# A change to a kernel

A Trainium2 kernel in Tile. Each change is traced through the code before it is run; then its result is given, and at the end why.

## The inputs

From the reference program:

~~~python
D_MODEL = 1024
BATCH = 1
SEQ = 1024
DEPTH = 1
GRID_W = 64
CTX_LEN = 256
N_MOD = 6
MLSTM_HEADS = 4
MLSTM_DQK = 128
MLSTM_DV = 256
MLSTM_CHUNK = 64
CONV_K = 5
DIFF_HEADS = 8
DIFF_HEAD_DIM = 64
Q_BLOCK = 128
ROPE_BASE = 10000.0
ROPE_AXIS_DIM = DIFF_HEAD_DIM // 2
ROPE_FREQS = ROPE_AXIS_DIM // 2
FFN_HIDDEN = -(-8 * D_MODEL // (3 * 256)) * 256
M_QK_W = MLSTM_HEADS * MLSTM_DQK
M_V_W = MLSTM_HEADS * MLSTM_DV
M_GATES = 4 * MLSTM_HEADS
DA_W = DIFF_HEADS * 2 * DIFF_HEAD_DIM
IN_SIZES = (M_QK_W, M_QK_W, M_V_W, M_V_W, M_GATES, DA_W, DA_W, DA_W, D_MODEL, D_MODEL)
IN_WIDTH = sum(IN_SIZES)
IN_SPLIT_POINTS = tuple(int(s) for s in np.cumsum(IN_SIZES)[:-1])
kernel_name = 'hybrid_mlstm_diffattn_dit_block'
_drawn_inputs = setup_inputs
def setup_inputs(seed: int = 0) -> dict:
    key = jax.random.key(seed)
    ks = jax.random.split(key, 32)
    def nrm(k, shape, s):
        return jax.random.normal(k, shape, jnp.float32) * s
    fg_base = jnp.linspace(3.0, 6.0, MLSTM_HEADS, dtype=jnp.float32)[None, :]
    b_gate = jnp.concatenate([
        nrm(ks[9], (DEPTH, MLSTM_HEADS), 0.1),
        fg_base + nrm(ks[10], (DEPTH, MLSTM_HEADS), 0.1),
        nrm(ks[11], (DEPTH, MLSTM_HEADS), 0.1),
        fg_base + nrm(ks[12], (DEPTH, MLSTM_HEADS), 0.1)], axis=-1)
    return {
        'x': nrm(ks[0], (BATCH, SEQ, D_MODEL), 1.0),
        'c': nrm(ks[1], (BATCH, D_MODEL), 1.0),
        'ctx': nrm(ks[2], (BATCH, CTX_LEN, D_MODEL), 1.0),
        'c_ctx': nrm(ks[3], (D_MODEL,), 1.0),
        'w_mod': nrm(ks[4], (DEPTH, D_MODEL, N_MOD * D_MODEL), D_MODEL ** -0.5),
        'b_mod': nrm(ks[5], (DEPTH, N_MOD * D_MODEL), 0.02),
        'norm1': 1.0 + nrm(ks[6], (DEPTH, D_MODEL), 0.02),
        'norm2': 1.0 + nrm(ks[7], (DEPTH, D_MODEL), 0.02),
        'w_in': nrm(ks[8], (DEPTH, D_MODEL, IN_WIDTH), D_MODEL ** -0.5),
        'b_gate': b_gate,
        'conv_w': nrm(ks[13], (DEPTH, CONV_K, 2 * M_QK_W), CONV_K ** -0.5),
        'conv_b': nrm(ks[14], (DEPTH, 2 * M_QK_W), 0.02),
        'mlstm_norm': 1.0 + nrm(ks[15], (DEPTH, M_V_W), 0.02),
        'q_norm': 1.0 + nrm(ks[16], (DEPTH, DIFF_HEAD_DIM), 0.02),
        'k_norm': 1.0 + nrm(ks[17], (DEPTH, DIFF_HEAD_DIM), 0.02),
        'lam_vecs': nrm(ks[18], (DEPTH, 4, DIFF_HEAD_DIM), 0.1),
        'diff_norm': 1.0 + nrm(ks[19], (DEPTH, 2 * DIFF_HEAD_DIM), 0.02),
        'w_branch_a': nrm(ks[20], (DEPTH, M_V_W, D_MODEL), M_V_W ** -0.5),
        'w_branch_b': nrm(ks[21], (DEPTH, DA_W, D_MODEL), DA_W ** -0.5),
        'w_out': nrm(ks[22], (DEPTH, D_MODEL, D_MODEL), D_MODEL ** -0.5),
        'w_ffn_in': nrm(ks[23], (DEPTH, D_MODEL, 2 * FFN_HIDDEN), D_MODEL ** -0.5),
        'w_ffn_out': nrm(ks[24], (DEPTH, FFN_HIDDEN, D_MODEL), FFN_HIDDEN ** -0.5),
    }
def setup_inputs(seed=0):
    import zlib
    import numpy as np
    out = dict(_drawn_inputs(seed))
    spreads = {}
    factors = {'norm1': 8.0,
     'norm2': 11.518,
     'conv_b': 200.0,
     'mlstm_norm': 94.022,
     'q_norm': 8.0,
     'k_norm': 8.0,
     'diff_norm': 80.003}
    for name, (base, spread) in spreads.items():
        noise = np.random.default_rng([zlib.crc32(name.encode()), seed]).standard_normal(out[name].shape)
        drawn = base * np.exp(spread * noise) if base else spread * noise
        out[name] = jnp.asarray(drawn.astype(out[name].dtype))
    for name, factor in factors.items():
        out[name] = (out[name] * factor).astype(out[name].dtype)
    return out
~~~

## The kernel

This version passes the check below. Parts that the changes do not touch are left out, as marked.

~~~python
# ... lines 1 to 3 stand in the diff
import concourse.bass as bass
import concourse.tile as tile
from concourse import mybir
F32 = mybir.dt.float32
F32R = mybir.dt.float32r
AF = mybir.ActivationFunctionType
ALU = mybir.AluOpType
AX = mybir.AxisListType
PSUM = bass.MemoryType.PSUM
DRAM = bass.MemoryType.DRAM
P = 128
D = 1024
S = 1024
CT = 256
KK = D // P
NT = S // P
NCT = CT // P
TOK = S + CT
NCH = TOK // P
MH = 4
DK = 128
DV = 256
CONV = 5
AH = 8
HD = 64
KEYS = TOK
HID = 2816
NHID = HID // P
# ... lines 32 to 46 stand in the diff
        r = raw.tile([P, width], F32, name="wr", tag=f"wr{width}")
        nc.sync.dma_start(r, src)
        hi = wp.tile([P, width], F32R, name="wh", tag=f"wh{width}")
        lo = wp.tile([P, width], F32R, name="wl", tag=f"wl{width}")
        nc.gpsimd.tensor_scalar(out=hi, in0=r, scalar1=1.0, scalar2=1.0, op0=ALU.mult, op1=ALU.mult)
        nc.vector.tensor_tensor(out=lo, in0=r, in1=hi.bitcast(F32), op=ALU.subtract)
        return hi, lo
    def dump(self, name, ap, sl=None):
        if name in self.dbg:
            d = self.dbg[name]
            self.nc.sync.dma_start(d if sl is None else d[sl], ap)
    def constants(self, st):
        nc, a = self.nc, self.a
        c = self.cst = self.pool(st, "cst")
        self.ident = c.tile([P, P], F32, name="ident")
        nc.sync.dma_start(self.ident, a["k_ident"])
# ... lines 63 to 77 left out
    def mod_tile(self, wp, ps, t, pieces=4):
        nc = self.nc
        R = ps.tile([P, 512], F32, name="modR", tag="modR")
        w = wp.tile([P, KK, 512], F32, name="wm", tag="wm")
        for i in range(pieces):
            k = KK // pieces
            nc.sync.dma_start(w[:, i * k:(i + 1) * k, :], self.a["w_mod"][t][:, i * k:(i + 1) * k, :])
        for kk in range(KK):
            g = kk % 4
            nc.tensor.matmul(R[32 * g:32 * g + 32, :], self.cpad[:, kk, :], w[:, kk, :],
                             start=(kk < 4), stop=(kk >= 4), skip_group_check=True)
        rs = wp.tile([P, 512], F32, name="modRs", tag="modRs")
        nc.scalar.copy(rs, R)
        return rs
    def mod_columns(self, ps, rs, t):
        nc = self.nc
        pc = ps.tile([P, 4, 2], F32, name="modC", tag="modC")
        for m in range(4):
            nc.tensor.matmul(pc[:, m, :], rs[:, m * P:(m + 1) * P], self.sel, start=True, stop=True)
        nc.vector.tensor_tensor(out=self.mod[:, 4 * t:4 * t + 4, :], in0=pc,
                                in1=self.cols[:, 4 * t:4 * t + 4].unsqueeze(2).to_broadcast([P, 4, 2]), op=ALU.add)
    def rstd_of(self, pool, ssq, n, count, scale=1.0):
        nc = self.nc
        v = pool.tile([P, n], F32, name="rsv", tag=f"rsv{n}")
        nc.gpsimd.tensor_scalar(out=v, in0=ssq, scalar1=1.0 / count, scalar2=EPS, op0=ALU.mult, op1=ALU.add)
        r = pool.tile([P, n], F32, name="rsr", tag=f"rsr{n}")
        nc.gpsimd.tensor_tensor(out=r, in0=v, in1=self.phalf[:, :n], op=ALU.pow)
        return r
    def phase_norm1(self):
        nc, a = self.nc, self.a
        with ExitStack() as st:
            p = self.pool(st, "n1", side="right", bufs=2)
            raw = self.pool(st, "n1raw", side="right", bufs=1)
            ps = self.pool(st, "n1ps", space=PSUM, bufs=2)
            groups = [("c", 0, 2), ("x", 0, 4), ("x", 4, 4)]
            xr = []
            for gi, (src, t0, n) in enumerate(groups):
                for t in range(t0, t0 + n):
                    x = raw.tile([P, D], F32, name="xr", tag="xr", bufs=10)
# ... lines 117 to 125 stand in the diff
                xs = []
                for t in range(n):
                    x = xr[i]
                    i += 1
                    junk = p.tile([P, D], F32, name="junk", tag="junk")
                    ssq = p.tile([P, 1], F32, name="ssq", tag="ssq")
                    nc.scalar.activation(junk, x, AF.Square, accum_out=ssq)
                    r = self.rstd_of(p, ssq, 1, D)
                    nc.vector.tensor_scalar(out=x, in0=x, scalar1=r, scalar2=None, op0=ALU.mult)
                    xs.append(x)
                xt = raw.tile([P, KK, n * P], F32, name="xt", tag=f"xt{gi}")
                xts.append(xt)
                for kk in range(KK):
                    pt = ps.tile([P, n * P], F32, name="pt", tag="pt")
                    for t in range(n):
                        nc.tensor.transpose(pt[:, t * P:(t + 1) * P], xs[t][:, kk * P:(kk + 1) * P], self.ident)
                    nc.scalar.copy(xt[:, kk, :], pt)
            for r in range(2):
                nc.vector.scalar_tensor_tensor(out=self.gn[:, :, r], in0=self.mod[:, 8:16, r], scalar=1.0,
                                               in1=self.cols[:, 48:56], op0=ALU.add, op1=ALU.mult)
            for gi, (src, t0, n) in enumerate(groups):
                r = 1 if src == "c" else 0
                hi_t, lo_t = (self.CH, self.CL) if src == "c" else (self.XH, self.XL)
                for kk in range(KK):
                    xt = xts[gi][:, kk, :]
                    hi = hi_t[:, kk, t0 * P:(t0 + n) * P]
                    lo = lo_t[:, kk, t0 * P:(t0 + n) * P]
                    nc.vector.tensor_scalar(out=xt, in0=xt, scalar1=self.gn[:, kk, r:r + 1],
                                            scalar2=self.mod[:, kk, r:r + 1], op0=ALU.mult, op1=ALU.add)
                    nc.scalar.copy(hi, xt)
                    nc.vector.tensor_tensor(out=lo, in0=xt, in1=hi.bitcast(F32), op=ALU.subtract)
# ... lines 157 to 165 left out
    def xpairs(self, t0, n, ctx=False):
        h, l = (self.CH, self.CL) if ctx else (self.XH, self.XL)
        return [(h[:, kk, t0:t0 + n], l[:, kk, t0:t0 + n]) for kk in range(KK)]
    def gates(self, wpools, ps, rows_out):
        nc, a, tc = self.nc, self.a, self.tc
        AT, ET = self.AT, self.ET
        with ExitStack() as st:
            p = self.pool(st, "gt", side="left")
            wh, wl = self.split_w(wpools, "g", a["w_g"], 1024)
            whv, wlv = wh.rearrange("p (k m) -> p k m", k=KK), wl.rearrange("p (k m) -> p k m", k=KK)
# ... lines 176 to 203 left out
            av = ig.rearrange("p (c s) -> p c s", c=NCH)
# ... lines 205 to 245 left out
            for c in range(NCH):
                pt = ps.tile([P, P], F32, name="gpt", tag="tr")
# ... lines 248 to 252 left out
    def qk_conv(self, wpools, ps, work, h, which, out):
        nc, a = self.nc, self.a
        ci = which * MH + h
        wh, wl = self.split_w(wpools, "qk", a["w_qk"][h, which], 1024)
        whv, wlv = wh.rearrange("p (k m) -> p k m", k=KK), wl.rearrange("p (k m) -> p k m", k=KK)
        wpair = [(whv[:, kk, :], wlv[:, kk, :]) for kk in range(KK)]
        for T, ctx, dest in out:
# ... lines 260 to 275 left out
    def phase_mlstm(self, hA_d):
        nc, a = self.nc, self.a
        with ExitStack() as st:
# ... lines 279 to 290 left out
            raw = self.pool(st, "mraw", side="right", bufs=2)
# ... lines 292 to 295 left out
            qk = self.pool(st, "mqk", side="right", bufs=2)
# ... lines 297 to 305 left out
    def proj256(self, wpools, src):
        out = []
        for half in range(2):
            wh, wl = self.split_w(wpools, "v", src[half], 1024)
# ... lines 310 to 312 left out
    def mlstm_head(self, wpools, ps, wk, vp, j, h, qT, kT, rows, mn, maskd, hA_d):
# ... lines 314 to 317 left out
        order = [0, 1, 2, 9, 3, 8, 4, 7, 5, 6]
# ... lines 319 to 334 left out
        for s in range(NCH):
            for d in range(2):
# ... lines 337 to 369 left out
                if s < NCH - 1:
                    pk = ps.tile([P, P], F32, name="pk", tag="tr")
                    nc.tensor.transpose(pk, kT[:, tok], self.ident)
                    kw = j.tile([P, P], F32, name="kw", tag=f"kw{d}")
# ... lines 374 to 383 left out
    def mlstm_out(self, ps, wk, j, h, t, wo, hs, mn, hA_d):
        nc = self.nc
        po = ps.tile([P, DV], F32, name="po", tag="pj")
        self.mm3(po, self.xpairs(t * P, P), wo)
        so = j.tile([P, DV], F32, name="so", tag="so")
        nc.scalar.activation(so, po, AF.Tanh, scale=0.5)
        nc.vector.tensor_scalar(out=so, in0=so, scalar1=0.5, scalar2=0.5, op0=ALU.mult, op1=ALU.add)
        nc.vector.tensor_tensor(out=so, in0=so, in1=mn[:, h * DV:(h + 1) * DV], op=ALU.mult)
        jk = j.tile([P, DV], F32, name="jk", tag="jk")
        ssq = j.tile([P, 1], F32, name="ssqh", tag="ssqh")
        nc.scalar.activation(jk, hs[:, t, :], AF.Square, accum_out=ssq)
        r = self.rstd_of(j, ssq, 1, DV)
        nc.vector.scalar_tensor_tensor(out=so, in0=hs[:, t, :], scalar=r, in1=so, op0=ALU.mult, op1=ALU.mult)
        pt = ps.tile([P, 2, P], F32, name="pht", tag="tr")
        for m in range(2):
            nc.tensor.transpose(pt[:, m, :], so[:, m * P:(m + 1) * P], self.ident)
        stg = j.tile([P, 2, P], F32, name="stg", tag="stg")
        nc.scalar.copy(stg, pt)
        nc.sync.dma_start(hA_d[2 * h:2 * h + 2, :, t * P:(t + 1) * P].rearrange("m p s -> p m s"), stg)
    def phase_attn(self, hB_d):
        nc, a = self.nc, self.a
        with ExitStack() as st:
            c = self.pool(st, "ac", side="right")
            C2 = c.tile([P, NT, 2, HD], F32, name="C2")
            S2 = c.tile([P, NT, 2, HD], F32, name="S2")
            kg = c.tile([P, HD], F32, name="kg")
            dn = c.tile([P, 1], F32, name="dn")
            nlam = c.tile([P, 1], F32, name="nlam")
            nc.sync.dma_start(dn, a["diff_norm"])
            nc.vector.tensor_scalar(out=dn, in0=dn, scalar1=1.0 - LAM_INIT, scalar2=None, op0=ALU.mult)
            nc.sync.dma_start(kg, a["qkn"][1, 0].partition_broadcast(P))
            with ExitStack() as st2:
                t = self.pool(st2, "at", side="right")
                gq = t.tile([P, 2, 2, HD], F32, name="gq")
                nc.sync.dma_start(gq.rearrange("p a b f -> p (a b f)"),
                                  a["qkn"].rearrange("a b f -> (a b f)").partition_broadcast(P))
                cs = t.tile([P, NT, 2, HD], F32, name="cs")
                nc.sync.dma_start(cs, a["k_rope"])
                for w in range(2):
                    for (dst, ai) in ((C2, 0), (S2, 1)):
                        nc.gpsimd.tensor_tensor(out=dst[:, :, w, :], in0=cs[:, :, ai, :],
                                                in1=gq[:, w, ai, :].unsqueeze(1).to_broadcast([P, NT, HD]), op=ALU.mult)
                lv = t.tile([P, 4, HD], F32, name="lv")
                nc.sync.dma_start(lv.rearrange("p a f -> p (a f)"),
                                  a["lam_vecs"].rearrange("a f -> (a f)").partition_broadcast(P))
                pr = t.tile([P, 2, HD], F32, name="lpr")
                nc.vector.tensor_tensor(out=pr, in0=lv[:, 0:4:2, :], in1=lv[:, 1:4:2, :], op=ALU.mult)
                l2 = t.tile([P, 2], F32, name="l2")
                nc.vector.reduce_sum(l2, pr, axis=AX.X)
                nc.scalar.activation(l2, l2, AF.Exp)
# ... lines 434 to 467 stand in the diff
            wh, wl = self.split_w(wpools, "da", self.a["w_da"][h, i], 768)
            whv, wlv = wh.rearrange("p (k m) -> p k m", k=2), wl.rearrange("p (k m) -> p k m", k=2)
            w += [(whv[:, kk, :], wlv[:, kk, :]) for kk in range(2)]
        hd["w"] = w
    def attn_proj(self, ps, j, hd, t):
        nc = self.nc
        ctx = t >= NT
        n = 256 if ctx else 384
        o = 384 - n
        pp = ps.tile([P, 384], F32, name="pp", tag="pp")
        w = [(wh[:, o:384], wl[:, o:384]) for wh, wl in hd["w"]]
        self.mm3(pp[:, o:384], self.xpairs((t - NT if ctx else t) * P, P, ctx), w)
        V = hd["V"]
# ... lines 481 to 593 stand in the diff
            raw = self.pool(st, "graw", side="right", bufs=2)
            wp = self.pool(st, "gw", side="right", bufs=3)
            ps = self.pool(st, "gps", space=PSUM, bufs=4)
            j = self.pool(st, "gj", side="right", bufs=2)
            xst = self.xst
            def load_h(pool, src, key):
                out = []
                for kk in range(KK):
                    r = raw.tile([P, S], F32, name="hraw", tag="wr1024")
                    nc.sync.dma_start(r, src[kk])
                    hi = pool.tile([P, S], F32R, name="hh", tag=f"hh{kk}")
                    lo = pool.tile([P, S], F32R, name="hl", tag=f"hl{kk}")
                    nc.scalar.copy(hi, r)
                    nc.vector.tensor_tensor(out=lo, in0=r, in1=hi.bitcast(F32), op=ALU.subtract)
                    out.append((hi, lo))
# ... lines 609 to 614 left out
            def weights(src):
                wh, wl = self.split_w((raw, wp), "m", src, 1024)
                whv, wlv = wh.rearrange("p (k m) -> p k m", k=KK), wl.rearrange("p (k m) -> p k m", k=KK)
                return [(whv[:, kk, :], wlv[:, kk, :]) for kk in range(KK)]
            xm = [(self.XH[:, kk, :], self.XL[:, kk, :]) for kk in range(KK)]
            def sig(dst, p):
                nc.scalar.activation(dst, p, AF.Tanh, scale=0.5)
                nc.gpsimd.tensor_scalar(out=dst, in0=dst, scalar1=0.5, scalar2=0.5, op0=ALU.mult, op1=ALU.add)
            with ExitStack() as st2:
                hp = self.pool(st2, "hA", side="left")
# ... lines 625 to 636 left out
            sgp = self.pool(st, "gsg", side="right", bufs=1)
# ... lines 638 to 656 left out
    def phase_mod2(self):
        nc, a = self.nc, self.a
        with ExitStack() as st:
# ... lines 660 to 663 left out
            for gi, t in ((0, 4), (0, 5), (1, 10), (1, 11)):
                rs = self.mod_tile(p, ps, t)
# ... lines 666 to 673 left out
    def phase_out(self, y, x1, XH2, XL2):
        nc, a = self.nc, self.a
        with ExitStack() as st:
            raw = self.pool(st, "oraw", side="right", bufs=1)
# ... lines 678 to 683 left out
            for half in range(2):
                w = []
                for i in range(4):
                    wh, wl = self.split_w((raw, wp), "o", a["w_out"][half, i], 1024)
# ... lines 688 to 690 left out
                for t in range(NT):
# ... lines 692 to 697 left out
                    po = ps.tile([P, 512], F32, name="poo", tag="poo")
# ... lines 699 to 702 left out
                    if half == 1:
                        jk = j.tile([P, D], F32, name="n2s", tag="n2s", bufs=1)
# ... lines 705 to 708 left out
                        for k4 in range(2):
                            pt = ps.tile([P, 4, P], F32, name="pt2", tag="pt2")
                            xt = j.tile([P, 4, P], F32, name="xt2", tag="xt2")
                            for k in range(4):
                                kk = k4 * 4 + k
                                nc.tensor.transpose(pt[:, k, :], jk[:, kk * P:(kk + 1) * P], self.ident)
                            for k in range(4):
                                kk = k4 * 4 + k
                                nc.vector.tensor_scalar(out=xt[:, k, :], in0=pt[:, k, :], scalar1=self.gn[:, kk, 2:3],
                                                        scalar2=self.mod[:, 24 + kk, 0:1], op0=ALU.mult, op1=ALU.add)
                            hi = XH2[:, 4 * k4:4 * k4 + 4, ts]
# ... lines 720 to 722 left out
    def phase_ffn(self, x1, XH2, XL2, out):
        nc, a = self.nc, self.a
        parts = [4, 4, 4, 4, 3, 3]
        with ExitStack() as st:
            raw = self.pool(st, "fraw", side="right", bufs=2)
            wp = self.pool(st, "fw", side="right", bufs=3)
            wo = self.pool(st, "fwo", side="right", bufs=4)
            ps = self.pool(st, "fps", space=PSUM, bufs=2)
            j = self.pool(st, "fj", side="right", bufs=2)
            up = self.pool(st, "fu", side="right", bufs=4)
            gp = self.pool(st, "fg", side="right", bufs=1)
            g2 = gp.tile([P, D], F32, name="g2")
            nc.sync.dma_start(g2, self.g_d[1])
            xm = [(XH2[:, kk, :], XL2[:, kk, :]) for kk in range(KK)]
            h0 = 0
            for pi, np_ in enumerate(parts):
                us, ws = [], []
                for i in range(np_):
                    hid = h0 + i
                    wpair = []
                    for ab in range(2):
                        wh, wl = self.split_w((raw, wp), "fi", a["w_fi"][hid, ab], 1024)
                        whv, wlv = wh.rearrange("p (k m) -> p k m", k=KK), wl.rearrange("p (k m) -> p k m", k=KK)
                        wpair.append([(whv[:, kk, :], wlv[:, kk, :]) for kk in range(KK)])
# ... lines 747 to 749 left out
                    for t0 in (0, 512):
# ... lines 751 to 754 left out
                        sas.append(sa)
                    for ti, t0 in enumerate((0, 512)):
# ... lines 757 to 760 left out
                        nc.scalar.copy(uh[:, t0:t0 + 512], sa)
                        nc.vector.tensor_tensor(out=ul[:, t0:t0 + 512], in0=sa, in1=uh[:, t0:t0 + 512].bitcast(F32),
                                                op=ALU.subtract)
                    us.append((uh, ul))
                    ws.append(self.split_w((raw, wo), "fo", a["w_fo"][hid], 1024))
                for t in range(NT):
                    ts = slice(t * P, (t + 1) * P)
                    for half in range(2):
                        hs = slice(half * 512, half * 512 + 512)
                        po = ps.tile([P, 512], F32, name="pfo", tag="pfo")
                        self.mm3(po, [(u[:, ts], l[:, ts]) for u, l in us], [(h[:, hs], l[:, hs]) for h, l in ws])
                        gy = j.tile([P, 512], F32, name="fgy", tag="fgy")
                        nc.vector.tensor_tensor(out=gy, in0=po, in1=g2[:, hs], op=ALU.mult)
                        nc.gpsimd.tensor_tensor(out=x1[:, t, hs], in0=x1[:, t, hs], in1=gy, op=ALU.add)
                    if pi == len(parts) - 1:
                        nc.sync.dma_start(out[ts, :], x1[:, t, :])
                h0 += np_
# ... lines 778 to 783 stand in the diff
            hB_d = dr.tile([AH, P, S], F32, name="hB_d")
            self.g_d = dr.tile([2, P, D], F32, name="g_d")
            self.xst = ExitStack()
            xp = self.pool(self.xst, "xn", side="left")
            self.XH = xp.tile([P, KK, S], F32R, name="XH")
            self.XL = xp.tile([P, KK, S], F32R, name="XL")
            cst2 = ExitStack()
            cp = self.pool(cst2, "cn", side="left")
            self.CH = cp.tile([P, KK, CT], F32R, name="CH")
            self.CL = cp.tile([P, KK, CT], F32R, name="CL")
            self.phase_norm1()
            self.dump("xh", self.XH.bitcast(F32))
# ... lines 796 to 803 left out
            self.phase_attn(hB_d)
            if upto == "attn":
                self.copy_dram("hB", hB_d); cst2.close(); self.xst.close(); return
# ... lines 807 to 809 left out
            yp = self.pool(yst, "y", side="right")
            y = yp.tile([P, KK, S], F32, name="y")
            self.phase_merge(hA_d, hB_d, y)
            self.dump("yT", y)
            x1p = self.pool(st, "x1", side="left")
            x1 = x1p.tile([P, NT, D], F32, name="x1")
            x2p = self.pool(st, "xn2", side="left")
# ... lines 817 to 824 left out
def rope_constants():
    rows = S // 64
    row = np.repeat(np.arange(rows, dtype=np.float32), 64)
    col = np.tile(np.arange(64, dtype=np.float32), rows)
    inv = np.float32(10000.0) ** (-np.arange(16, dtype=np.float32) / np.float32(16))
    ang = np.concatenate([row[:, None] * inv, col[:, None] * inv], axis=-1).astype(np.float32)
    cos, sin = np.cos(ang).astype(np.float32), np.sin(ang).astype(np.float32)
    t = np.zeros((S, 2, HD), np.float32)
# ... lines 833 to 844 left out
def arrange(inputs):
    f = {k: np.asarray(v) for k, v in inputs.items()}
    w_in = f["w_in"][0]
    cuts = np.cumsum([512, 512, 1024, 1024, 16, 1024, 1024, 1024, 1024, 1024])
# ... lines 849 to 866 left out
    A["convw"] = np.concatenate([f["conv_w"][0].T.reshape(8, P, CONV), f["conv_b"][0].reshape(8, P, 1)],
                                axis=2).transpose(1, 0, 2)
# ... lines 869 to 894 left out
def kernel(**inputs):
# ... lines 896 to 899 left out
    aps = {}
    for n, v in arrays.items():
        aps[n] = nc.dram_tensor(n, v.shape, mybir.dt.from_np(v.dtype), kind="ExternalInput").ap()
    aps["out"] = nc.dram_tensor("out", (S, D), F32, kind="ExternalOutput").ap()
# ... lines 904 to 907 left out
~~~

## The check

Each version is built for the chip and then run in the instruction-level simulator with its race detector on. The run must end, and the outputs must be finite and agree with the reference within bounds. A version can fail by a data race, a semaphore race, a deadlock, NaN or inf, wrong values, a read of memory that it has not written, or a refusal by the build. The simulator fills memory that was never written with NaN and refuses most reads of bytes that still belong to an earlier tile. Tile gives a tile its slot at its first write; tiles of one tag take their slots in the order in which the code first writes them, while other ready work may be reordered; a deadlock over slots is found when the kernel is built. The race detector takes semaphore waits and drains, with what follows from them, as order. Queue order serves between TensorE's matmuls and transposes, except in the row-tile case below; on another engine it does not order a compute instruction's write after an earlier compute instruction's read, whatever the distance. It also counts as data races, when nothing orders them, two engines on one PSUM bank and 32-partition quadrant, reads included; two matmuls from different row tiles of one tiling mode into one bank and quadrant; and two Pool instructions in which different Q7 cores both read or both write the same 16 partitions, the cores being counted from each operand's start partition. A wait on an engine's compute instruction covers its earlier compute instructions. Most reads of SBUF or PSUM bytes last written under another tensor's name are refused, padding included.

## Change 1, to the kernel above

~~~diff
--- before.py
+++ after.py
@@ -1,3 +1,4 @@
+import heapq
 import math
 from contextlib import ExitStack
 import numpy as np
@@ -32,15 +33,192 @@
 EPS = 1e-6
 LAM_INIT = 0.8 - 0.6 * math.exp(-0.3 * 0)
 BIG = 1e30
+DEBUG = None
+class Engine:
+    def __init__(self, rec, name):
+        self._rec, self._name = rec, name
+    def __getattr__(self, func):
+        return lambda *args, **kw: self._rec.add(self._name, func, args, kw)
+class Recorder:
+    DELAY = {"tensor": 0.2, "scalar": 0.15, "vector": 0.17, "gpsimd": 0.15, "sync": 0.0}
+    SAME = {"tensor": 0.0, "scalar": 0.1, "vector": 0.127, "gpsimd": 0.09, "sync": 0.0}
+    def __init__(self, nc):
+        self.nc = nc
+        for e in self.DELAY:
+            setattr(self, e, Engine(self, e))
+        self.rank = 0.0
+        self.clear()
+    def clear(self):
+        self.ops, self.preds, self.hist = [], [], {}
+    @staticmethod
+    def region(ap):
+        dims = ap.ap
+        if ap.space == DRAM:
+            lo = ap.offset + sum(min(0, s * (n - 1)) for s, n in dims)
+            hi = ap.offset + sum(max(0, s * (n - 1)) for s, n in dims) + 1
+            return 0, 1, lo, hi
+        p0 = ap.start_partition()
+        row = dims[0][0]
+        off = ap.offset - p0 * row
+        lo = off + sum(min(0, s * (n - 1)) for s, n in dims[1:])
+        hi = off + sum(max(0, s * (n - 1)) for s, n in dims[1:]) + 1
+        if ap.space == PSUM:
+            return 0, P, 0, 4096
+        return p0, p0 + dims[0][1], lo, hi
+    def add(self, eng, func, args, kw):
+        aps = [v for v in args if isinstance(v, bass.AP)]
+        named = [k for k in kw if isinstance(kw[k], bass.AP)]
+        outs = []
+        if "out" in kw:
+            outs.append(kw["out"])
+        else:
+            outs.append(aps.pop(0))
+        if "accum_out" in kw:
+            outs.append(kw["accum_out"])
+        ins = aps + [kw[k] for k in named if k not in ("out", "accum_out")]
+        i = len(self.ops)
+        preds = set()
+        for wr, group in ((False, ins), (True, outs)):
+            for ap in group:
+                p0, p1, f0, f1 = self.region(ap)
+                h = self.hist.setdefault(ap.name, [])
+                keep = []
+                shared = ap.space == PSUM
+                for e in h:
+                    if e[0] < p1 and p0 < e[1] and e[2] < f1 and f0 < e[3]:
+                        other = shared and (e[5] == i or self.ops[e[5]][0] != eng)
+                        if (wr or e[4] or other) and e[5] != i:
+                            preds.add(e[5])
+                        if wr and p0 <= e[0] and e[1] <= p1 and f0 <= e[2] and e[3] <= f1:
+                            continue
+                    keep.append(e)
+                keep.append((p0, p1, f0, f1, wr, i))
+                self.hist[ap.name] = keep
+        self.ops.append((eng, func, args, kw, self.rank, self.cost(eng, func, outs, ins, kw)))
+        self.preds.append(preds)
+    @staticmethod
+    def cost(eng, func, outs, ins, kw):
+        n = 1
+        for s, c in outs[0].ap[1:]:
+            n *= c
+        n_in = 1
+        for s, c in ins[0].ap[1:] if ins else ():
+            n_in *= c
+        if eng == "tensor":
+            if func == "transpose":
+                return 0.109
+            if ins[0].dtype == F32R:
+                return n / 2400 * (1 if n >= 256 else 4) + 0.003
+            return max(n / 600 + 0.005, 0.22 if n >= P else 0.43)
+        if eng == "vector":
+            n = max(n, n_in)
+            wide = [a for a in ins if a.size() > P]
+            if func in ("reciprocal",):
+                return 0.065 + 0.00615 * n
+            fast = len(wide) <= 1 and all(a.space != PSUM for a in ins + outs) and func != "reduce_max" and func != "reduce_sum"
+            return 0.07 + (0.00052 if fast else 0.00104) * n + 0.06 * sum(a.size() == P for a in ins[1:])
+        if eng == "scalar":
+            return 0.05 + 0.00083 * n + (0.09 if "accum_out" in kw else 0.0) + 0.1 * sum(a.size() == P for a in ins[1:])
+        if eng == "gpsimd":
+            if func == "tensor_tensor":
+                return (0.1 + 0.002 * n) if kw["op"] != ALU.pow else 0.3 + 0.17 * n
+            return 0.1 + 0.00105 * n
+        return outs[0].nbytes() / 360e3
+    def order(self):
+        ops, preds = self.ops, self.preds
+        n = len(ops)
+        succ = [[] for _ in range(n)]
+        left = [len(p) for p in preds]
+        for i, p in enumerate(preds):
+            for q in p:
+                succ[q].append(i)
+        ready = [0.0] * n
+        free = {e: 0.0 for e in self.DELAY}
+        dma = 0.0
+        waiting = {e: [] for e in self.DELAY}
+        avail = {e: [] for e in self.DELAY}
+        for i in range(n):
+            if not left[i]:
+                heapq.heappush(waiting[ops[i][0]], (0.0, i))
+        out = []
+        while len(out) < n:
+            best = None
+            for e in free:
+                w, av = waiting[e], avail[e]
+                while w and w[0][0] <= free[e] + 0.02:
+                    r, i = heapq.heappop(w)
+                    heapq.heappush(av, (ops[i][4], i))
+                if av:
+                    t, i = free[e], av[0][1]
+                elif w:
+                    t, i = w[0]
+                else:
+                    continue
+                if best is None or t < best[0]:
+                    best = (t, e, i, bool(av))
+            t, e, i, from_av = best
+            heapq.heappop(avail[e] if from_av else waiting[e])
+            t = max(t, ready[i])
+            c = ops[i][5]
+            if e == "sync":
+                free[e] = t + 0.08
+                dma = max(dma, t + 0.6) + c
+                end = dma + 1.6
+            else:
+                end = free[e] = t + c
+            out.append((t, i))
+            for k in succ[i]:
+                d = self.SAME[e] if ops[k][0] == e else self.DELAY[e]
+                ready[k] = max(ready[k], end + d)
+                left[k] -= 1
+                if not left[k]:
+                    heapq.heappush(waiting[ops[k][0]], (ready[k], k))
+        self.span = max(free.values())
+        if DEBUG is not None:
+            DEBUG.append((self.span, [(t, ops[i][5], ops[i][0], ops[i][1], ops[i][2], ops[i][3], i) for t, i in out], preds))
+        return [i for _, i in out]
+    def flush(self):
+        for i in self.order():
+            eng, func, args, kw = self.ops[i][:4]
+            getattr(getattr(self.nc, eng), func)(*args, **kw)
+        self.clear()
+class Slots:
+    def __init__(self, pool, bufs, psum):
+        self.pool, self.bufs, self.psum = pool, bufs, psum
+        self.tags = {}
+    def tile(self, shape, dtype, name, tag=None, bufs=None):
+        tag = tag or name
+        n = 1
+        for d in shape[1:]:
+            n *= d
+        if tag not in self.tags:
+            size = -(-n // 512) * 512 if self.psum else n
+            self.tags[tag] = [[self.pool.tile([P, size], dtype, name=f"{name}{i}", tag=f"{tag}_{i}", bufs=1)
+                               for i in range(bufs or self.bufs)], 0, shape[0], n]
+        t = self.tags[tag]
+        buf = t[0][t[1] % len(t[0])]
+        t[1] += 1
+        v = buf[0:shape[0], 0:n]
+        if len(shape) == 2:
+            return v
+        names = "abcd"[:len(shape) - 1]
+        return v.rearrange("p (" + " ".join(names) + ") -> p " + " ".join(names),
+                           **{x: d for x, d in zip(names[1:], shape[2:])})
 class Net:
     def __init__(self, tc, a, dbg=None):
-        self.tc, self.nc, self.a = tc, tc.nc, a
+        self.tc, self.nc, self.a = tc, Recorder(tc.nc), a
         self.dbg = dbg or {}
     def pool(self, st, name, bufs=1, space=None, side=None):
-        kw = dict(name=name, bufs=bufs, side=side, reuse_waits="tile")
+        kw = dict(name=name, bufs=1, side=side)
+        if space != DRAM:
+            kw["reuse_waits"] = "tile"
         if space is not None:
             kw["space"] = space
-        return st.enter_context(self.tc.tile_pool(**kw))
+        p = st.enter_context(self.tc.tile_pool(**kw))
+        if space == DRAM:
+            return p
+        st.callback(self.nc.flush)
+        return Slots(p, bufs, space == PSUM)
     def split_w(self, pools, key, src, width):
         nc = self.nc
         raw, wp = pools
@@ -117,9 +295,8 @@
                     nc.sync.dma_start(x, a["ctx" if src == "c" else "x"][t * P:(t + 1) * P, :])
                     xr.append(x)
                 if gi == 0:
-                    mods = [self.mod_tile(p, ps, t) for t in (0, 1, 2, 3)]
-                    for t in range(4):
-                        self.mod_columns(ps, mods[t], t)
+                    for m in range(4):
+                        self.mod_columns(ps, self.mod_tile(p, ps, m), m)
             xts = []
             i = 0
             for gi, (src, t0, n) in enumerate(groups):
@@ -434,34 +611,73 @@
                 nc.vector.tensor_tensor(out=nlam, in0=l2[:, 1:2], in1=l2[:, 0:1], op=ALU.subtract)
                 nc.vector.tensor_scalar(out=nlam, in0=nlam, scalar1=-LAM_INIT, scalar2=None, op0=ALU.add)
             self.ac = dict(C2=C2, S2=S2, kg=kg, dn=dn, nlam=nlam)
-            raw = self.pool(st, "araw", side="right", bufs=3)
+            raw = self.pool(st, "araw", side="right", bufs=2)
             wp = self.pool(st, "aw", side="right", bufs=4)
             ps = self.pool(st, "aps", space=PSUM, bufs=1)
             kv = self.pool(st, "akv", side="right", bufs=2)
             j = self.pool(st, "aj", side="right", bufs=2)
-            Sc = ps.tile([P, 2 * KEYS], F32, name="Sc")
-            heads = [None] * AH
-            heads[0] = self.attn_head_alloc(kv, 0)
+            self.ps = ps
+            self.X = ps.tile([P, 512], F32, name="X")
+            heads = {0: self.attn_head_alloc(kv, 0)}
+            nc.rank = -3.0
+            order = [NT + t for t in range(NCT)] + list(range(NT))
             self.attn_weights((raw, wp), heads[0], 0)
-            for t in range(NCH):
-                self.attn_proj(ps, j, heads[0], t)
-            for h in range(AH):
-                if h + 1 < AH:
+            lag = None
+            for t in order:
+                fin = self.attn_proj(ps, j, heads[0], t)
+                if lag:
+                    lag()
+                lag = fin
+            lag()
+            G = AH * NT
+            q = self.attn_query(j, heads[0], 0)
+            cur = self.attn_scores1(j, heads[0], q)
+            self.attn_scores2(j, heads[0], q, cur)
+            q = self.attn_query(j, heads[0], 1)
+            tail = lag = None
+            for g in range(G):
+                h, qt = divmod(g, NT)
+                if qt == 0 and h + 1 < AH:
+                    nc.rank = g + 0.4
                     heads[h + 1] = self.attn_head_alloc(kv, h + 1)
                     self.attn_weights((raw, wp), heads[h + 1], h + 1)
-                nxt = list(range(NCH)) if h + 1 < AH else []
-                for qt in range(NT):
-                    self.attn_tile(ps, j, Sc, heads[h], h, qt, hB_d)
-                    for _ in range(2 if qt < 2 else 1):
-                        if nxt:
-                            self.attn_proj(ps, j, heads[h + 1], nxt.pop(0))
-                heads[h] = None
+                    todo = list(order)
+                nex = None
+                if g + 1 < G:
+                    hd = heads[(g + 1) // NT]
+                    nc.rank = g
+                    nex = self.attn_scores1(j, hd, q)
+                    nc.rank = g + 0.1
+                    self.attn_scores2(j, hd, q, nex)
+                nc.rank = g + 0.2
+                fin = self.attn_values(j, heads[h], h, qt, cur, hB_d)
+                if tail:
+                    nc.rank = g + 0.4
+                    tail()
+                tail = fin
+                if h + 1 < AH:
+                    nc.rank = g + 0.6
+                    n = (2, 1, 1, 1, 1, 1, 2, 1)[qt]
+                    for _ in range(n):
+                        fin = self.attn_proj(ps, j, heads[h + 1], todo.pop(0))
+                        if lag:
+                            lag()
+                        lag = fin
+                    if not todo:
+                        lag()
+                        lag = None
+                if g + 2 < G:
+                    nc.rank = g + 0.3
+                    q = self.attn_query(j, heads[(g + 2) // NT], (g + 2) % NT)
+                cur = nex
+            tail()
+            nc.rank = 0.0
     def attn_head_alloc(self, kv, h):
         return dict(
             B=kv.tile([P, 2, KEYS], F32R, name="B", tag="B"),
             V=kv.tile([P, NCH, 2 * P], F32R, name="V", tag="V"),
-            RQ=kv.tile([P, NT, P], F32, name="RQ", tag="RQ"),
-            rq=kv.tile([P, NT, 2], F32, name="rq", tag="rq"))
+            RQ=kv.tile([P, NT, P], F32, name="RQ", tag="RQ", bufs=1),
+            rq=kv.tile([P, NT, 2], F32, name="rq", tag="rq", bufs=1))
     def attn_weights(self, wpools, hd, h):
         w = []
         for i in range(4):
@@ -481,113 +697,127 @@
         nc.scalar.copy(V[:, t, 0:P], pp[:, 256:384])
         nc.vector.tensor_tensor(out=V[:, t, P:2 * P], in0=pp[:, 256:384], in1=V[:, t, 0:P].bitcast(F32), op=ALU.subtract)
         g0 = o // HD
-        G = 4 - g0
         qk = j.tile([P, 4, HD], F32, name="qk", tag="qk")
         nc.scalar.copy(qk[:, g0:4, :], pp[:, o:256].rearrange("p (g f) -> p g f", f=HD))
         sq = j.tile([P, 4, HD], F32, name="sq", tag="sq", bufs=1)
-        nc.scalar.activation(sq[:, g0:4, :], pp[:, o:256].rearrange("p (g f) -> p g f", f=HD), AF.Square)
+        nc.scalar.activation(sq[:, g0:4, :], qk[:, g0:4, :], AF.Square)
         ssq = j.tile([P, 4], F32, name="assq", tag="assq")
         nc.vector.reduce_sum(ssq[:, g0:4], sq[:, g0:4, :], axis=AX.X)
         rs = j.tile([P, 4], F32, name="ars", tag="ars")
         nc.gpsimd.tensor_scalar(out=rs[:, g0:4], in0=ssq[:, g0:4], scalar1=1.0 / HD, scalar2=EPS, op0=ALU.mult, op1=ALU.add)
         nc.gpsimd.tensor_tensor(out=rs[:, g0:4], in0=rs[:, g0:4], in1=self.phalf[:, g0:4], op=ALU.pow)
+        C2, S2 = self.ac["C2"], self.ac["S2"]
+        two = lambda x: x.unsqueeze(2).to_broadcast([P, 2, 2, HD])
+        grp = lambda x: x.rearrange("p (w s) f -> p w s f", w=2)
         if not ctx:
             nc.gpsimd.tensor_scalar(out=hd["rq"][:, t, :], in0=rs[:, 0:2], scalar1=HD ** -0.5, scalar2=1.0,
                                     op0=ALU.mult, op1=ALU.mult)
-            C2, S2 = self.ac["C2"], self.ac["S2"]
-            qs = j.tile([P, 4, HD], F32, name="qs", tag="qs")
+            qs = j.tile([P, 4, HD], F32, name="qs", tag="qs", bufs=1)
             nc.scalar.copy(qs.rearrange("p g (a b f) -> p (g a) b f", a=2, b=2)[:, :, ::-1, :],
-                           pp[:, 0:256].rearrange("p (g b f) -> p g b f", b=2, f=16))
-            for w2 in range(2):
-                g = slice(2 * w2, 2 * w2 + 2)
-                nc.gpsimd.tensor_tensor(out=qk[:, g, :], in0=qk[:, g, :],
-                                        in1=C2[:, t, w2, :].unsqueeze(1).to_broadcast([P, 2, HD]), op=ALU.mult)
-                nc.gpsimd.tensor_tensor(out=qs[:, g, :], in0=qs[:, g, :],
-                                        in1=S2[:, t, w2, :].unsqueeze(1).to_broadcast([P, 2, HD]), op=ALU.mult)
-            nc.vector.tensor_tensor(out=hd["RQ"][:, t, :].rearrange("p (g f) -> p g f", g=2), in0=qk[:, 0:2, :],
+                           qk.rearrange("p g (a b f) -> p (g a) b f", a=2, b=2))
+            nc.gpsimd.tensor_tensor(out=grp(qk), in0=grp(qk), in1=two(C2[:, t]), op=ALU.mult)
+            nc.gpsimd.tensor_tensor(out=grp(qs), in0=grp(qs), in1=two(S2[:, t]), op=ALU.mult)
+            nc.gpsimd.tensor_tensor(out=hd["RQ"][:, t, :].rearrange("p (g f) -> p g f", g=2), in0=qk[:, 0:2, :],
                                     in1=qs[:, 0:2, :], op=ALU.add)
-            nc.vector.tensor_tensor(out=qk[:, 2:4, :], in0=qk[:, 2:4, :], in1=qs[:, 2:4, :], op=ALU.add)
+            nc.gpsimd.tensor_tensor(out=qk[:, 2:4, :], in0=qk[:, 2:4, :], in1=qs[:, 2:4, :], op=ALU.add)
         else:
-            nc.vector.tensor_tensor(out=qk[:, 2:4, :], in0=qk[:, 2:4, :],
+            nc.gpsimd.tensor_tensor(out=qk[:, 2:4, :], in0=qk[:, 2:4, :],
                                     in1=self.ac["kg"].unsqueeze(1).to_broadcast([P, 2, HD]), op=ALU.mult)
-        kd = j.tile([P, 2, 2, HD], F32, name="kd", tag="kd")
+        def finish():
+            kd = j.tile([P, 2, 2, HD], F32, name="kd", tag="kd", bufs=1)
+            for s in range(2):
+                nc.scalar.activation(kd[:, s, :, :], qk[:, 2 + s, :].unsqueeze(1).to_broadcast([P, 2, HD]), AF.Copy,
+                                     scale=rs[:, 2 + s:3 + s])
+            pk = self.X[:, 256:512].rearrange("p (s m) -> p s m", s=2)
+            for s in range(2):
+                nc.tensor.transpose(pk[:, s, :], kd[:, s, :, :].rearrange("p a f -> p (a f)"), self.ident)
+            B = hd["B"][:, :, t * P:(t + 1) * P]
+            nc.scalar.copy(B, pk)
+            nc.vector.tensor_tensor(out=B[64:128], in0=pk[64:128], in1=B[64:128].bitcast(F32), op=ALU.subtract)
+        return finish
+    def qk_product(self, Sc, X, B):
+        for half in range(2):
+            for c in range(0, KEYS, 512):
+                n = min(512, KEYS - c)
+                self.nc.tensor.matmul(Sc[:, c:c + n], X[half], B[:, c:c + n], start=(half == 0), stop=(half == 1))
+    def soft_exp(self, j, Sc, out, s):
+        nc = self.nc
+        nb = j.tile([P, 1], F32, name="nb", tag=f"nb{s}")
+        nc.vector.reduce_max(nb, Sc, axis=AX.X, negate=True)
+        zz = j.tile([P, 1], F32, name="zz", tag=f"zz{s}")
+        nc.scalar.activation(out, Sc, AF.Exp, bias=nb, scale=1.0, accum_out=zz)
+        return zz
+    def attn_query(self, j, hd, qt):
+        nc = self.nc
+        qd = j.tile([P, 2, 2, HD], F32, name="qd", tag="qd", bufs=1)
         for s in range(2):
-            nc.vector.tensor_scalar(out=kd[:, s, :, :], in0=qk[:, 2 + s, :].unsqueeze(1).to_broadcast([P, 2, HD]),
-                                    scalar1=rs[:, 2 + s:3 + s], scalar2=None, op0=ALU.mult)
-        pk = ps.tile([P, 2, P], F32, name="pk", tag="tr")
-        for s in range(2):
-            nc.tensor.transpose(pk[:, s, :], kd[:, s, :, :].rearrange("p a f -> p (a f)"), self.ident)
-        B = hd["B"][:, :, t * P:(t + 1) * P]
-        nc.scalar.copy(B, pk)
-        nc.vector.tensor_tensor(out=B[64:128], in0=pk[64:128], in1=B[64:128].bitcast(F32), op=ALU.subtract)
-    def attn_tile(self, ps, j, Sc, hd, h, qt, hB_d):
-        nc = self.nc
-        qd = j.tile([P, 2, 2, HD], F32, name="qd", tag="qd")
-        nc.gpsimd.tensor_scalar(out=qd, in0=hd["RQ"][:, qt, :].rearrange("p (s f) -> p s f", s=2).unsqueeze(2)
-                                .to_broadcast([P, 2, 2, HD]), scalar1=1.0, scalar2=1.0, op0=ALU.mult, op1=ALU.mult)
-        pq = ps.tile([P, 2, P], F32, name="pq", tag="tr")
+            nc.gpsimd.tensor_scalar(out=qd[:, s], in0=hd["RQ"][:, qt, s * HD:(s + 1) * HD].unsqueeze(1)
+                                    .to_broadcast([P, 2, HD]), scalar1=hd["rq"][:, qt, s:s + 1], scalar2=1.0,
+                                    op0=ALU.mult, op1=ALU.mult)
+        pq = self.X[:, 256:512].rearrange("p (s m) -> p s m", s=2)
         for s in range(2):
             nc.tensor.transpose(pq[:, s, :], qd[:, s, :, :].rearrange("p a f -> p (a f)"), self.ident)
         Ah = j.tile([P, 2, P], F32R, name="Ah", tag="Ah")
         Al = j.tile([P, 2, P], F32R, name="Al", tag="Al")
         nc.scalar.copy(Ah, pq)
         nc.vector.tensor_tensor(out=Al, in0=pq, in1=Ah.bitcast(F32), op=ALU.subtract)
-        cuts = [[(0, 512), (512, 1024), (1024, 1280)], [(0, 256), (256, 768), (768, 1280)]]
-        e, z = [], []
-        for s in range(2):
-            for X in (Ah, Al):
-                for (a0, a1) in cuts[s]:
-                    nc.tensor.matmul(Sc[:, s * KEYS + a0:s * KEYS + a1], X[:, s, :], hd["B"][:, s, a0:a1],
-                                     start=(X is Ah), stop=(X is Al))
-            ss = Sc[:, s * KEYS:(s + 1) * KEYS]
-            mx = j.tile([P, 1], F32, name="mx", tag=f"mx{s}")
-            nc.vector.reduce_max(mx, ss, axis=AX.X)
-            nb = j.tile([P, 1], F32, name="nb", tag=f"nb{s}")
-            nc.vector.tensor_scalar(out=nb, in0=mx, scalar1=hd["rq"][:, qt, s:s + 1], scalar2=-1.0, op0=ALU.mult, op1=ALU.mult)
-            zz = j.tile([P, 1], F32, name="zz", tag=f"zz{s}")
-            if s == 0:
-                ee = j.tile([P, KEYS], F32, name="e1", tag="e1")
-            else:
-                ee = ss
-            nc.scalar.activation(ee, ss, AF.Exp, bias=nb, scale=hd["rq"][:, qt, s:s + 1], accum_out=zz)
-            e.append(ee)
-            z.append(zz)
+        return Ah, Al
+    def big(self):
+        return self.ps.tile([P, 3 * 512], F32, name="T", tag="T", bufs=2)[:, 0:KEYS]
+    def attn_scores1(self, j, hd, q):
+        S1 = self.big()
+        self.qk_product(S1, (q[0][:, 0, :], q[1][:, 0, :]), hd["B"][:, 0, :])
+        e = j.tile([P, KEYS], F32, name="e", tag="e")
+        return dict(e=e, z=self.soft_exp(j, S1, e, 0))
+    def attn_scores2(self, j, hd, q, cur):
+        nc = self.nc
+        S2 = self.big()
+        self.qk_product(S2, (q[0][:, 1, :], q[1][:, 1, :]), hd["B"][:, 1, :])
+        e2 = j.tile([P, KEYS], F32, name="e2", tag="e2", bufs=1)
+        z2 = self.soft_exp(j, S2, e2, 1)
         cf = j.tile([P, 1], F32, name="cf", tag="cf")
-        nc.vector.reciprocal(cf, z[1])
-        nc.vector.tensor_scalar(out=cf, in0=cf, scalar1=z[0], scalar2=self.ac["nlam"], op0=ALU.mult, op1=ALU.mult)
-        w = e[0]
-        nc.vector.scalar_tensor_tensor(out=w, in0=e[1], scalar=cf, in1=w, op0=ALU.mult, op1=ALU.add)
-        po = ps.tile([P, 2 * P], F32, name="po", tag="po")
-        for k0 in range(0, NCH, 4):
-            nk = min(4, NCH - k0)
-            pt = ps.tile([P, 4, P], F32, name="pt", tag="tr")
-            for k in range(nk):
-                nc.tensor.transpose(pt[:, k, :], w[:, (k0 + k) * P:(k0 + k + 1) * P], self.ident)
-            wh = j.tile([P, 4, P], F32R, name="wTh", tag="wTh")
-            wl = j.tile([P, 4, P], F32R, name="wTl", tag="wTl")
-            nc.scalar.copy(wh[:, 0:nk, :], pt[:, 0:nk, :])
-            nc.vector.tensor_tensor(out=wl[:, 0:nk, :], in0=pt[:, 0:nk, :], in1=wh[:, 0:nk, :].bitcast(F32), op=ALU.subtract)
-            for k in range(nk):
-                kk = k0 + k
-                nc.tensor.matmul(po, wh[:, k, :], hd["V"][:, kk, :], start=(kk == 0), stop=False)
-                nc.tensor.matmul(po, wl[:, k, :], hd["V"][:, kk, :], start=False, stop=(kk == NCH - 1))
+        nc.vector.reciprocal(cf, z2)
+        nc.vector.tensor_scalar(out=cf, in0=cf, scalar1=cur["z"], scalar2=self.ac["nlam"], op0=ALU.mult, op1=ALU.mult)
+        w = cur["e"]
+        nc.vector.scalar_tensor_tensor(out=w, in0=e2, scalar=cf, in1=w, op0=ALU.mult, op1=ALU.add)
+    def attn_values(self, j, hd, h, qt, cur, hB_d):
+        nc = self.nc
+        w = cur["e"]
+        po = self.X[:, 0:256]
+        T = self.big()
+        for k in range(NCH):
+            nc.tensor.transpose(T[:, k * P:(k + 1) * P], w[:, k * P:(k + 1) * P], self.ident)
+        wt = j.tile([P, KEYS], F32, name="wT", tag="wT", bufs=1)
+        wh = j.tile([P, KEYS], F32R, name="wTh", tag="wTh", bufs=1)
+        wl = j.tile([P, KEYS], F32R, name="wTl", tag="wTl", bufs=1)
+        nc.scalar.copy(wt, T)
+        for k0, k1 in ((0, 640), (640, 1280)):
+            nc.gpsimd.tensor_scalar(out=wh[:, k0:k1], in0=wt[:, k0:k1], scalar1=1.0, scalar2=1.0, op0=ALU.mult, op1=ALU.mult)
+            nc.vector.tensor_tensor(out=wl[:, k0:k1], in0=wt[:, k0:k1], in1=wh[:, k0:k1].bitcast(F32), op=ALU.subtract)
+        for half, x in enumerate((wh, wl)):
+            for k in range(NCH):
+                nc.tensor.matmul(po, x[:, k * P:(k + 1) * P], hd["V"][:, k, :], start=(half == 0 and k == 0),
+                                 stop=(half == 1 and k == NCH - 1))
         o = j.tile([P, P], F32, name="o", tag="o")
         nc.scalar.copy(o, po[:, P:2 * P])
         nc.vector.tensor_tensor(out=o, in0=po[:, 0:P], in1=o, op=ALU.add)
-        jk = j.tile([P, P], F32, name="ojk", tag="ojk", bufs=1)
+        jk = j.tile([P, 4, HD], F32, name="sq", tag="sq", bufs=1).rearrange("p g f -> p (g f)")[:, 0:P]
         ssq = j.tile([P, 1], F32, name="ossq", tag="ossq")
         nc.scalar.activation(jk, o, AF.Square, accum_out=ssq)
+        z1 = cur["z"]
         ez = j.tile([P, 1], F32, name="ez", tag="ez")
-        nc.vector.tensor_scalar(out=ez, in0=z[0], scalar1=z[0], scalar2=EPS, op0=ALU.mult, op1=ALU.mult)
+        nc.vector.tensor_scalar(out=ez, in0=z1, scalar1=z1, scalar2=EPS, op0=ALU.mult, op1=ALU.mult)
         r = j.tile([P, 1], F32, name="orr", tag="orr")
         nc.vector.scalar_tensor_tensor(out=r, in0=ssq, scalar=1.0 / P, in1=ez, op0=ALU.mult, op1=ALU.add)
         nc.gpsimd.tensor_tensor(out=r, in0=r, in1=self.phalf[:, 0:1], op=ALU.pow)
         nc.gpsimd.tensor_scalar(out=o, in0=o, scalar1=r, scalar2=1.0, op0=ALU.mult, op1=ALU.mult)
-        pt = ps.tile([P, P], F32, name="pto", tag="tr")
-        nc.tensor.transpose(pt, o, self.ident)
-        stg = j.tile([P, P], F32, name="ostg", tag="ostg")
-        nc.scalar.activation(stg, pt, AF.Copy, scale=self.ac["dn"])
-        nc.sync.dma_start(hB_d[h, :, qt * P:(qt + 1) * P], stg)
+        def finish():
+            pt = self.X[:, 0:P]
+            nc.tensor.transpose(pt, o, self.ident)
+            stg = j.tile([P, P], F32, name="ostg", tag="ostg")
+            nc.scalar.activation(stg, pt, AF.Copy, scale=self.ac["dn"])
+            nc.sync.dma_start(hB_d[h, :, qt * P:(qt + 1) * P], stg)
+        return finish
     def phase_merge(self, hA_d, hB_d, y):
         nc, a = self.nc, self.a
         with ExitStack() as st:
@@ -778,6 +1008,7 @@
     def build(self, upto="all"):
         a = self.a
         with ExitStack() as st:
+            st.enter_context(self.tc.manual_schedule())
             self.constants(st)
             dr = self.pool(st, "dr", space=DRAM)
             hA_d = dr.tile([KK, P, S], F32, name="hA_d")
~~~

### Trace

1. The diff, in its order.
 - Adds `heapq`, `Recorder` (logs each call, derives `preds`, re-emits in a modelled order) and `Slots` (one fixed tile per slot, handed out round robin).
 - `Net.pool` opens Tile pools with `bufs=1`, returns `Slots`, and registers `flush` on exit.
 - `phase_norm1`: each `modRs` is consumed by `mod_columns` at once.
 - `phase_attn`: `araw` bufs 3 to 2; new PSUM tile `X`; a loop over 64 tiles that scores one tile ahead, queries two ahead, and projects the next head meanwhile.
 - `attn_head_alloc`: `RQ` and `rq` get `bufs=1`.
 - `attn_proj`: rotation moves to Pool, and the K transposes and the writes of `B` move into a deferred `finish`.
 - `attn_tile` is split into `attn_query`, `attn_scores1`, `attn_scores2`, `attn_values`; tag `T` with 2 buffers.
 - `build` enters `manual_schedule()`.

2. `Recorder.add`. For a write, every overlapping earlier entry becomes a predecessor (`wr or e[4] or other`); for a read, every overlapping write does. A covering write drops older entries only after adding them to `preds`. PSUM regions are the whole tile. Negative steps and zero broadcasts go through the min/max sums. So each emitted order keeps the recorded program order for every overlapping pair, and Tile derives its semaphores from that emission. The meaning of the kernel is therefore the recorded order: a read recorded before its write stays before it.

3. `flush` on pool exit. The callback is registered after `enter_context`, so it runs before that pool closes. Nothing is emitted after its memory is released. This closes.

4. `Slots` has a new demand: a view handed out twice is simply shared, so a live view must not outlast its ring. In `phase_norm1`, `modRs` has 2 slots and each is read before the next call. The `xr` tag has 10 slots for 2+4+4 tiles. `pt` first asks for 256 columns, rounded to 512, and later groups use 512. These close. Ring depths inside the omitted lines cannot be counted.

5. PSUM in attention: `T` is 3 banks times 2, `X` is 1, `pp` is 384 columns rounded to 512, 1 bank. That is 8 of 8. Could a transpose into `X[:, 256:512]` clear the `has_written` bits during the `po` accumulation in `X[:, 0:256]`? The Trainium skill, "PSUM", says that a `first_mm` matmul clears the whole bank's bits on the quadrants it writes. All accesses to `X` with a write are ordered as recorded, and the 20 `po` matmuls are recorded back to back, so no transpose enters the group. This closes.

6. `qk_product` writes columns 0, 512 and 1024 with 512, 512 and 256: one bank each, `half` 0 starting and `half` 1 stopping. Each bank holds one group. Operands sit in SBUF. Pool instructions touch only SBUF, `wt`, `qk`, `qs` and `RQ` among others; `wt` exists because Pool cannot read PSUM. Legal.

7. Space, per partition. `XH`, `XL`, `CH`, `CL`: 81920. `ac`: about 8500. `araw`: 6144. `aw`: 4 x 2 x 3072 = 24576. `kv`: 20480 + 20480 + 4096 + about 100. `aj`: 2048 + 4 x 1024 + 4096 + 10240 + 5120 + 15360 + 2048 and small columns, about 43650. Sum near 210000 of about 212,800. The constants pool must fit in about 2.8 KB; its visible tiles (`ident` 512) are small, and the rest stands in omitted lines. Not refutable from the print.

8. `RQ` with one slot: does head h+1 overwrite rows that head h still queries? The projection order is 8, 9, 0, ..., 7, with counts (2,1,1,1,1,1,2,1). At qt=1, t=0 is written, when queries 0 to 2 are recorded. At qt=5, t=4 is written, with queries to 6 done. At qt=6, t=5 and t=6 are written; query 7 was recorded at qt=5. Then query 0 of the next head reads `RQ[0]`, written at qt=1. At qt=7, t=7 is written and query 1 reads row 1. No clobber; this closes.

9. `B` of the next head: is it complete before its first scores? Writers: `finish`, at `hd["B"][:, :, t * P:(t + 1) * P]`, run as `lag`, one projection late. Reader: `attn_scores1`, with `hd["B"][:, 0, :]`, all 1280 columns.
 Prologue, head 0: ten projections, then a final `lag()`, then scores. Complete.
 Head 1, during g=0..7. g=0: projections 8 and 9, finish 8. g=1: projection 0, finish 9. g=2 to g=5: projections 1 to 4, finishes 0 to 3. g=6: projections 5 and 6, finishes 4 and 5. Nine projections are done; `todo` still holds 7 and `lag` holds the finish of 6.
 g=7: `g + 1 < G`, so `hd = heads[(g + 1) // NT]` is `heads[1]`, and `self.attn_scores1(j, hd, q)` is recorded first. Only afterwards, below `attn_values`, come `attn_proj(heads[h + 1], 7)`, the finish of 6, and `if not todo: lag()` with the finish of 7.

10. So at g=7 the matmuls over `B[:, 0, 512:1024]` read columns 768:1024, blocks 6 and 7, before anything has written them. `B` has two slots; head 1 is the second allocation, hence slot 1, which the prologue and head 0 never touched. The second score call repeats this for `B[:, 1, :]`. Could the reordering rescue it? By step 2 the later writes take the reads as predecessors, so rank and time cannot move them ahead.

11. What do those bytes hold? Slot 1 of `B` lies about 49 to 59 KB into the right-side stack. `n1` (junk 8 KB, `wm` 32 KB, `modRs` 4 KB) and then `n1raw` with ten 4 KB `xr` tiles lay over that range earlier, under other names, and the mLSTM phase used that side too. The read therefore meets another tensor's bytes, which the check refuses. Had nothing lain there, it would be NaN fill, still unwritten memory. For head 2 onwards the slot would hold blocks of head h-2, hence wrong keys, but head 1 comes first.

12. Weighing. The `B` read fails on every schedule, because the record fixes it. The space sum is tight but unproven, and would show earlier, at the build. The `X` sharing and single-slot `RQ` hold. The forecast is a refused read of `B` blocks 6 and 7 in the first scores of head 1.

Verdict before the run: it reads memory that it has not written, or goes out of bounds (chance of passing: 5 in 100).

### Result

The version read memory that it had not written, or went out of bounds.

~~~text
RuntimeError: Attempt to read data for sbuf tensor B1_4833 (id: 139) accessed memory that's potentially conflicting with
  - xt0_122 (line 196, 
~~~

## Trying a fix

Steps 9 and 10 found this. `B1_4833` is slot 1 of `B`, first used by head 1; blocks 6 and 7 are unwritten at its first scores. The conflicting owner that the message shows is `xt0_122` from `n1raw`, not step 11's `xr`; line 196 belongs to that entry, where the message is cut.

~~~diff
--- before.py
+++ after.py
@@ -658,5 +658,5 @@
                 if h + 1 < AH:
                     nc.rank = g + 0.6
-                    n = (2, 1, 1, 1, 1, 1, 2, 1)[qt]
+                    n = (2, 1, 1, 2, 1, 1, 2, 0)[qt]
                     for _ in range(n):
                         fin = self.attn_proj(ps, j, heads[h + 1], todo.pop(0))
@@ -664,5 +664,5 @@
                             lag()
                         lag = fin
-                    if not todo:
+                    if not todo and lag:
                         lag()
                         lag = None
~~~

The counts still sum to 10, but the last projection and its `finish` are now recorded at `qt` 6, before the next head's scores at `qt` 7. The guard keeps `lag` from being called as None there. `RQ` rows 2 and 3 are rewritten at `qt` 3, when queries to 4 are recorded; row 7 at `qt` 6, after query 7. No space is added. A fault hidden in the later phases is the remaining risk. Chance of passing: 84 in 100.

The patched version passed the check.

The passing run bears out that blocks 6 and 7 of `B` came too late; the patched version was not run on a chip. The patch cures the fault and gives up the projection recorded beside `qt` 7. No run tested the guard alone, though by the code `n` is 0 there and `lag` is None. By the code it would also do to keep the old counts and record `qt` 7's projection, with the `finish` calls of 6 and 7, ahead of `attn_scores1`; that was not run.

## Why change 1 failed

The rule, from the check: most reads of memory that was never written, or of bytes last written under another tensor's name, are refused, and the scores' read of `B` was one of them. In the earlier kernel all ten projections, each writing `B` at once, preceded the next head's first tile.

By the code a chip is harmed: those scores use stale bytes as keys (not run).

The trace in hindsight. Steps 9 and 10 decided it; their counts recompute. Step 11's "ten 4 KB `xr` tiles" over the slot was a guess at the layout. Step 2's "every overlapping pair" is too wide: two SBUF reads get no edge. Step 1's sentence on `Net.pool` is too wide: a DRAM pool is returned as it is, with no `Slots` and no `flush` callback. Step 1's "rotation moves to Pool" is too wide as well: the multiplies by `C2` and `S2` were already on `nc.gpsimd`; the adds and the `kg` multiply moved. The doubt of step 7, which rested on omitted constants, is settled: the kernel was built and ran to the read, and the patched version passed.

To carry over. When a software-pipelined loop moves the reads of a buffer ahead or defers its writes, count the finished writes at the first read of the next buffer, in recorded order, against every column that read covers.
